# A change to a kernel

A Trainium2 kernel in raw Bass. Each change is traced through the code before it is run; then its result is given, and at the end why.

## The inputs

From the reference program:

~~~python
D_MODEL = 2048
BATCH = 1
SEQ = 256
DEPTH = 1
CHUNK = 64
N_META = 16
MIX_WIDTH = D_MODEL
LRU_WIDTH = MIX_WIDTH // 2
LRU_BLOCKS = 8
LRU_BLOCK_W = LRU_WIDTH // LRU_BLOCKS
CONV_W = 4
LRU_C = 8.0
ATT_HEADS = 8
ATT_QK_DIM = (MIX_WIDTH - LRU_WIDTH) // (2 * ATT_HEADS)
ATT_V_DIM = 2 * ATT_QK_DIM
ATT_WIDTH = ATT_HEADS * ATT_V_DIM
QK_WIDTH = ATT_HEADS * 2 * ATT_QK_DIM
IN_PROJ_WIDTH = 2 * LRU_WIDTH + 2 * QK_WIDTH + ATT_WIDTH
Q_BLOCK = 128
N_GROUPS = 4
EXPERTS_PER_GROUP = 4
N_EXPERTS = N_GROUPS * EXPERTS_PER_GROUP
TOP_K_INNER = 2
D_EXPERT = 512
RMS_EPS = 1e-6
kernel_name = "hybrid_rglru_diffattn_hmoe_block"
_drawn_inputs = setup_inputs
def setup_inputs(seed: int = 0) -> dict:
    key = jax.random.key(seed)
    ks = jax.random.split(key, 28)
    f32 = jnp.float32
    def nrm(k, shape, scale):
        return jax.random.normal(k, shape, f32) * scale
    rad = jax.random.uniform(ks[10], (DEPTH, LRU_WIDTH), f32, 0.9, 0.999)
    s = rad ** (1.0 / LRU_C)
    lru_a_param = jnp.log(s) - jnp.log1p(-s)
    return {
        "x": nrm(ks[0], (BATCH, SEQ, D_MODEL), 1.0),
        "meta_tokens": nrm(ks[1], (N_META, D_MODEL), 1.0),
        "norm1_g": 1.0 + nrm(ks[2], (DEPTH, D_MODEL), 0.02),
        "w_in": nrm(ks[3], (DEPTH, D_MODEL, IN_PROJ_WIDTH), D_MODEL ** -0.5),
        "conv_w": nrm(ks[4], (DEPTH, CONV_W, LRU_WIDTH), CONV_W ** -0.5),
        "conv_b": nrm(ks[5], (DEPTH, LRU_WIDTH), 0.02),
        "gate_a_w": nrm(ks[6], (DEPTH, LRU_BLOCKS, LRU_BLOCK_W, LRU_BLOCK_W), LRU_BLOCK_W ** -0.5),
        "gate_a_b": nrm(ks[7], (DEPTH, LRU_WIDTH), 0.02),
        "gate_x_w": nrm(ks[8], (DEPTH, LRU_BLOCKS, LRU_BLOCK_W, LRU_BLOCK_W), LRU_BLOCK_W ** -0.5),
        "gate_x_b": nrm(ks[9], (DEPTH, LRU_WIDTH), 0.02),
        "lru_a_param": lru_a_param,
        "lambda_q1": nrm(ks[11], (DEPTH, ATT_QK_DIM), 0.1),
        "lambda_k1": nrm(ks[12], (DEPTH, ATT_QK_DIM), 0.1),
        "lambda_q2": nrm(ks[13], (DEPTH, ATT_QK_DIM), 0.1),
        "lambda_k2": nrm(ks[14], (DEPTH, ATT_QK_DIM), 0.1),
        "subln_g": 1.0 + nrm(ks[15], (DEPTH, ATT_V_DIM), 0.02),
        "w_out": nrm(ks[16], (DEPTH, MIX_WIDTH, D_MODEL), MIX_WIDTH ** -0.5),
        "norm2_g": 1.0 + nrm(ks[17], (DEPTH, D_MODEL), 0.02),
        "router_g_w": nrm(ks[18], (DEPTH, D_MODEL, N_GROUPS), D_MODEL ** -0.5),
        "router_g_b": nrm(ks[19], (DEPTH, N_GROUPS), 0.01),
        "router_e_w": nrm(ks[20], (DEPTH, D_MODEL, N_EXPERTS), D_MODEL ** -0.5),
        "router_e_b": nrm(ks[21], (DEPTH, N_EXPERTS), 0.01),
        "exp_w_gate": nrm(ks[22], (DEPTH, N_EXPERTS, D_MODEL, D_EXPERT), D_MODEL ** -0.5),
        "exp_w_up": nrm(ks[23], (DEPTH, N_EXPERTS, D_MODEL, D_EXPERT), D_MODEL ** -0.5),
        "exp_w_down": nrm(ks[24], (DEPTH, N_EXPERTS, D_EXPERT, D_MODEL), D_EXPERT ** -0.5),
        "final_norm_g": 1.0 + nrm(ks[25], (D_MODEL,), 0.02),
    }
def setup_inputs(seed=0):
    import zlib
    import numpy as np
    out = dict(_drawn_inputs(seed))
    spreads = {}
    factors = {'gate_a_b': 8.0,
     'gate_x_b': 8.0,
     'subln_g': 3.583,
     'norm2_g': 3.93,
     'router_g_b': 8.0,
     'router_e_b': 8.0,
     'final_norm_g': 2.721}
    for name, (base, spread) in spreads.items():
        noise = np.random.default_rng([zlib.crc32(name.encode()), seed]).standard_normal(out[name].shape)
        drawn = base * np.exp(spread * noise) if base else spread * noise
        out[name] = __import__('jax').numpy.asarray(drawn.astype(out[name].dtype))
    for name, factor in factors.items():
        out[name] = (out[name] * factor).astype(out[name].dtype)
    return out
~~~

## The kernel

This version passes the check below. Parts that the changes do not touch are left out, as marked.

~~~python
from contextlib import ExitStack
import concourse.bass as bass
from concourse import mybir
P = 128
D = 2048
KC = D // P
TX = 256
NM = 16
T = NM + TX
NT = TX // P
HEADS = 8
DH = 64
# ... lines 13 to 25 left out
PW = 2 * F
# ... lines 27 to 34 left out
N_QKV = 3 * HEADS
N_LRU = 2 * LB
N_OUT = D // P
LRU0 = N_QKV
OUT0 = N_QKV + N_LRU
N_CHUNKS = OUT0 + N_OUT
QKV_RING = 3
TURN_BANKS = 6
RING = 4
# ... lines 44 to 52 left out
def ds(start, size):
    return bass.ds(start, size)
class Steps:
    def __init__(self, eng, sem):
        self.eng, self.sem, self.base, self.k = eng, sem, 0, 0
# ... lines 58 to 67 left out
def looped(eng, steps, first, count, body, per_body, ticks=None):
# ... lines 69 to 78 left out
def build(nc, x, meta_tokens, norm1_g, w_in, conv_w, conv_b, gate_a_w, gate_a_b, gate_x_w, gate_x_b,
          lru_a_param, lambda_q1, lambda_k1, lambda_q2, lambda_k2, subln_g, w_out, norm2_g,
          router_g_w, router_g_b, router_e_w, router_e_b, exp_w_gate, exp_w_up, exp_w_down,
          final_norm_g, out):
    with ExitStack() as ctx:
        ctx.enter_context(nc.allow_non_contiguous_dma("small parameter loads"))
        def sem(name):
            return ctx.enter_context(nc.semaphore(name))
# ... lines 87 to 99 left out
            return nc.alloc_sbuf_tensor_at(name, shape, dt, offset=offset), offset, offset + n
        def region(start, end, *parts):
            o = start
            got = []
            for name, shape, dt in parts:
                t, _, o = place(name, shape, dt, o)
                got.append(t)
            assert o <= end, (parts[-1][0], o, end)
            return got
        h_res, _, _ = place("h_res", [P, NT, D], F32)
        mix_hi, MIX, _ = place("mix_hi", [P, KC, TX], F32R)
# ... lines 111 to 119 stand in the diff
        for s in range(RING):
            t, o, _ = place(f"raw{s}", [P, KC, P], F32)
            raw.append(t)
            w_lo.append(place(f"w_lo{s}", [P, KC, P], F32R, o)[0])
            w_hi.append(place(f"w_hi{s}", [P, KC, P], F32R)[0])
        STAGE_END = base[0]
        WREG = base[0]
        m_raw, m_lo, m_hi = [], [], []
        SLOT_BYTES = 4 * PW
        for n in range(SLOTS):
            here = None if n < SLOTS - 2 else STAGE + 2 * SLOT_BYTES * (n - (SLOTS - 2))
            t, o, _ = place(f"m_raw{n}", [P, PW], F32, here)
            m_raw.append(t)
            m_lo.append(place(f"m_lo{n}", [P, PW], F32R, o)[0])
            m_hi.append(place(f"m_hi{n}", [P, PW], F32R, None if here is None else here + SLOT_BYTES)[0])
        WREG_END = base[0]
        hn_lo, hn_hi, gu_sb, th, h_f, h_hl, sel, ident_r, rt, back, gates, tok = region(
            STAGE + 4 * SLOT_BYTES, STAGE_END, ("hn_lo", [P, NT, KC, P], F32R), ("hn_hi", [P, NT, KC, P], F32R),
            ("gu_sb", [P, 2, F], F32), ("th", [P, FC, C], F32), ("h_f", [P, FC, C], F32),
# ... lines 139 to 145 stand in the diff
            ("q_t", [P, TX], F32), ("k_t", [P, T], F32), ("v_t", [P, T], F32), ("v_tm", [P, NT, P], F32),
            ("v_meta", [NM, P], F32), ("s_sb", [P, 2, SW], F32), ("a_sb", [P, SW], F32),
            ("at_x", [P, NT, TX], F32), ("at_m", [NM, TX], F32), ("o_sb", [P, NT, P], F32),
            ("u_pad", [P, CONVW - 1 + T], F32), ("yg_t", [P, 2, TX], F32), ("xc", [P, T], F32),
            ("th_ri", [P, 2, T], F32), ("a_t", [P, T], F32), ("tg", [P, T], F32),
            ("lr1", [P, T], F32), ("lr2", [P, T], F32), ("lr3", [P, T], F32), ("gl1", [P, 2, TX], F32),
            ("gl2", [P, 2, TX], F32), ("hs_t", [P, 2, T], F32), ("g_w", [P, 2, 2, P], F32), ("lru_f", [P, TX], F32), ("junk_a", [P, NT, P], F32))
        yout, fgain = region(WREG, WREG_END, ("yout", [P, NT, D], F32), ("fgain", [P, D], F32))
        def small(name, shape, dt=F32):
            return place(name, shape, dt)[0]
        ident = small("ident", [P, P])
# ... lines 157 to 162 left out
        rw = small("rw", [P, KC, NG + NE])
# ... lines 164 to 172 left out
        stat = small("stat", [P, 96])
# ... lines 174 to 176 left out
        h_s = [small(f"h_s{i}", [P, NT, P]) for i in range(2)]
        h_tt = [small(f"h_t{i}", [P, TX]) for i in range(2)]
        sg = small("sg", [P, 1])
        ps = ctx.enter_context(nc.psum_tensor("ps", [P, 8, 512], F32))
# ... lines 181 to 184 left out
        wg_rows = exp_w_gate[0].rearrange("e (p c) f -> e p (c f)", c=KC)
        wu_rows = exp_w_up[0].rearrange("e (p c) f -> e p (c f)", c=KC)
# ... lines 187 to 191 left out
        raw_in = [sem(f"raw_in{i}") for i in range(RING)]
# ... lines 193 to 201 left out
        hi_ready, lo_ready, chunk_done, acc_out = sem("hi_ready"), sem("lo_ready"), sem("chunk_done"), sem("acc_out")
        v_turned, v_out = sem("v_turned"), sem("v_out")
        scores_done, biased = sem("scores_done"), sem("biased")
        max_ready, probs_ready, a_ready = sem("max_ready"), sem("probs_ready"), sem("a_ready")
        a_turned, a_out = sem("a_turned"), sem("a_out")
        o_done, o_sq, o_ms, o_rstd, o_out, o_turned = (sem("o_done"), sem("o_sq"), sem("o_ms"), sem("o_rstd"),
                                                       sem("o_out"), sem("o_turned"))
        mix_hi_ready, mix_lo_ready = sem("mix_hi_ready"), sem("mix_lo_ready")
        xc_ready, gates_done, th_ri_ready, ix_ready, at_ready = (
            sem("xc_ready"), sem("gates_done"), sem("th_ri_ready"), sem("ix_ready"), sem("at_ready"))
        q_ready, sqrt_ready, scanned, lru_ready = sem("q_ready"), sem("sqrt_ready"), sem("scanned"), sem("lru_ready")
        gelu_in, gelu_th, gelu_ready = sem("gelu_in"), sem("gelu_th"), sem("gelu_ready")
        o_back, h_ready, h_kept, h_turned, h_t_ready, logits_done = (
# ... lines 215 to 221 stand in the diff
        members, ranks_done, sel_ready, tab_ready = (
            sem("members"), sem("ranks_done"), sem("sel_ready"), sem("tab_ready"))
        m_hi_ready, m_lo_dve, m_lo_pool = sem("m_hi_ready"), sem("m_lo_dve"), sem("m_lo_pool")
        part_used, gathered, listed, x_rows_left, x_rows_right = (
            sem("part_used"), sem("gathered"), sem("listed"), sem("x_rows_left"), sem("x_rows_right"))
        x_turned, x_even, x_odd = sem("x_turned"), sem("x_even"), sem("x_odd")
        g_copied, u_copied, g_turned, u_turned, th_ready = (
            sem("g_copied"), sem("u_copied"), sem("g_turned"), sem("u_turned"), sem("th_ready"))
        gated = sem("gated")
        h_f_ready, h_hi_ready, h_ready_e = sem("h_f_ready"), sem("h_hi_ready"), sem("h_ready_e")
        tok_ready, back_ready = sem("tok_ready"), sem("back_ready")
# ... lines 233 to 235 left out
        def chunk_use(n_slot, phase, i):
            before = {"qkv": 0, "lru": HEADS, "out": HEADS + N_LRU // RING}[phase]
            if n_slot == RING - 1 and phase != "qkv":
# ... lines 239 to 249 left out
        HRS, YSQ, YRS = 36, 38, 40
# ... lines 251 to 253 left out
        def qkv_src(h, j):
            return w_in_rows[:, :, ds(2 * LW + j * 1024 + h * P, P)]
        def lru_src(g, j):
            return w_in_rows[:, :, ds(j * LW + g * P, P)]
        block = ctx.enter_context(nc.Block())
        @block.sync
        def _(sp_e):
            eng = sp_e
            eng.dma_start(metan[:, :], meta_tokens).then_inc(x_in[2], 16)
            eng.dma_start(h_res[:, 0, :], x_rows[:, 0, :]).then_inc(x_in[0], 16)
            eng.dma_start(h_res[:, 1, :], x_rows[:, 1, :]).then_inc(x_in[1], 16)
            def load_qkv(h, j, first=False):
                n = 3 * h + j
                if not is0(h):
                    eng.wait_ge(chunk_done, n - QKV_RING + 1)
                eng.dma_start(raw[j][:, :, :], qkv_src(h, j)).then_inc(raw_in[j], 16)
            for j in range(3):
                load_qkv(0, j)
                if j == 0:
                    for r, src in ((ROW_G1, norm1_g[0].rearrange("(c p) -> c p", p=P)),
                                   (ROW_G2, norm2_g[0].rearrange("(c p) -> c p", p=P)),
# ... lines 275 to 281 left out
            for k, lam in enumerate((lambda_q1, lambda_q2, lambda_k1, lambda_k2)):
                eng.dma_start(lam_in[:, k, :], lam.partition_broadcast(P)).then_inc(misc_in, 16)
            eng.dma_start(rw[:, :, 0:NG], router_g_w[0].rearrange("(c p) g -> p c g", p=P)).then_inc(misc_in, 16)
            eng.dma_start(rw[:, :, NG:], router_e_w[0].rearrange("(c p) g -> p c g", p=P)).then_inc(misc_in, 16)
            eng.dma_start(rb[:, 0:NG], router_g_b.partition_broadcast(P)).then_inc(misc_in, 16)
            eng.dma_start(rb[:, NG:], router_e_b.partition_broadcast(P)).then_inc(misc_in, 16)
# ... lines 288 to 290 left out
            def load_lru(i):
                for s in range(RING):
                    if is0(i):
                        if s < QKV_RING:
                            eng.wait_ge(chunk_done, LRU0 - QKV_RING + s + 1)
                    else:
                        eng.wait_ge(chunk_done, LRU0 + RING * i + s - RING + 1)
                    eng.dma_start(raw[s][:, :, :], lru_src(2 * i + s // 2, s % 2)).then_inc(raw_in[s], 16)
                    if s % 2 == 0:
# ... lines 300 to 302 left out
                        eng.dma_start(g_w[:, s // 2, 0, :], gate_a_w[0, ds(g, 1)].rearrange("g i j -> i (g j)"))\
                           .then_inc(gates_in[s // 2], 16)
                        eng.dma_start(g_w[:, s // 2, 1, :], gate_x_w[0, ds(g, 1)].rearrange("g i j -> i (g j)"))\
# ... lines 306 to 308 left out
                load_lru(i)
            def load_out(m, s):
                eng.wait_ge(chunk_done, OUT0 + m - RING + 1)
                eng.dma_start(raw[s][:, :, :], w_out_rows[:, :, ds(m * P, P)]).then_inc(raw_in[s], 16)
            def load_part(e, s):
                if s < 16:
                    rows = (wg_rows if s < 8 else wu_rows)[ds(e, 1), :, (s % 8) * PW:(s % 8 + 1) * PW]
                else:
                    rows = wd_rows[ds(e, 1), (s - 16) // 2, :, (s % 2) * PW:(s % 2 + 1) * PW]
                eng.dma_start(m_raw[s % SLOTS][:, :], rows.rearrange("e p n -> (e p) n")).then_inc(slot_in[s % SLOTS], 16)
            for s in range(RING):
# ... lines 320 to 339 stand in the diff
            def load_unit(k, e):
                for s in range(PARTS):
                    eng.wait_ge(part_used, PARTS * k + s - SLOTS + 1)
                    load_part(e, s)
            with eng.Fori(1, NE) as k:
                load_unit(k, k)
            eng.wait_ge(tab_ready, 1)
            units = eng.value_load(tab_i[0:1, N_TAB:N_TAB + 1], min_val=NE, max_val=NE + MORE)
            with eng.Fori(NE, NE + MORE) as k:
                with eng.If(units > k):
                    e = eng.value_load(tab_i[0:1, ds(k - NE, 1)], min_val=0, max_val=NE - 1)
# ... lines 351 to 353 left out
            eng.dma_start(fgain[:, :], final_norm_g.partition_broadcast(P)).then_inc(fgain_in, 16)
            for t in range(NT):
                for j in range(2):
                    eng.wait_ge(yout_ready, 2 * t + j + 1)
                    cs = slice(j * D // 2, (j + 1) * D // 2)
# ... lines 359 to 361 left out
        def _(eng):
# ... lines 363 to 419 left out
                step.done(eng.tensor_scalar(gl1[:, b, :], gl1[:, b, :], 0.044715, 1.0, ALU.mult, ALU.add))
                eng.tensor_tensor(gl1[:, b, :], gl1[:, b, :], yg, ALU.mult).then_inc(gelu_in, 1)
                eng.wait_ge(gelu_th, g + 1)
                apart(eng)
                step.done(eng.tensor_scalar(gl2[:, b, :], gl2[:, b, :], 1.0, 0.5, ALU.add, ALU.mult))
                eng.tensor_tensor(gl1[:, b, :], gl2[:, b, :], yg, ALU.mult).then_inc(gelu_ready, 1)
            def lru_pair(i):
                lru(i, 0)
                lru(i, 1)
            lru_pair(0)
# ... lines 430 to 446 stand in the diff
                eng.tensor_tensor(m_lo[n][:, :], m_raw[n][:, :], m_hi[n][:, :].bitcast(F32), ALU.subtract)\
                   .then_inc(m_lo_pool, 1)
            def unit(k):
                for s in POOL_PARTS:
                    m_low(k, s)
            unit(0)
            with eng.Fori(1, NE) as k:
                unit(k)
            eng.wait_ge(tab_ready, 1)
            units = eng.value_load(tab_i[0:1, N_TAB:N_TAB + 1], min_val=NE, max_val=NE + MORE)
# ... lines 457 to 464 left out
        def _(eng):
            step = Steps(eng, act_step)
            for t in range(NT):
                eng.wait_ge(x_in[t], 16)
                eng.activation(junk[:, :], h_res[:, t, :], ACT.Square, accum_out=stat[:, SQ + t:SQ + t + 1])\
                   .then_inc(sq_ready, 1)
                eng.wait_ge(sq_ready, t + 1)
            def hi(n, s, use):
                eng.wait_ge(raw_in[s], 16 * use)
                eng.activation(w_hi[s][:, :, :], raw[s][:, :, :], ACT.Copy).then_inc(hi_ready, 1)
            hi(0, 0, 1)
            eng.wait_ge(rstd_ready, 2)
            eng.activation(xn[:, 1, :], h_res[:, 1, :], ACT.Copy, scale=stat[:, RSTD + 1:RSTD + 2]).then_inc(xn1_ready, 1)
            eng.wait_ge(cols_ready, 1)
            for c in range(KC):
                eng.wait_ge(xt_turned, c + 1)
                eng.activation(xt_hi[:, c, :], ps[:, 1 + c % TURN_BANKS, 0:T], ACT.Copy,
                               scale=col[:, ROW_G1 + c:ROW_G1 + c + 1]).then_inc(xt_hi_ready, 1)
# ... lines 483 to 494 left out
            def mix_high(h):
                eng.wait_ge(o_turned, h + 1)
                eng.activation(mix_hi[:, ds(LB + h, 1), :].rearrange("p a t -> p (a t)"), ps[:, 6, 0:TX], ACT.Copy,
                               scale=sg[:, 0:1]).then_inc(mix_hi_ready, 1)
# ... lines 499 to 506 left out
            def qkv(h):
# ... lines 508 to 510 left out
                eng.wait_ge(chunk_done, n + 1)
                eng.activation(q_t[:, :], ps[:, 0, 0:TX], ACT.Copy).then_inc(acc_out, 1)
                if not is0(h):
                    o_squares(h - 1)
                eng.wait_ge(chunk_done, n + 2)
                eng.activation(k_t[:, :], ps[:, 1, 0:T], ACT.Copy).then_inc(acc_out, 1)
# ... lines 517 to 521 left out
                eng.wait_ge(chunk_done, n + 3)
                eng.activation(v_t[:, :], ps[:, 2, 0:T], ACT.Copy).then_inc(acc_out, 1)
# ... lines 524 to 526 left out
            def gelu_tanh(g, b):
                eng.wait_ge(gelu_in, g + 1)
                eng.activation(gl2[:, b, :], gl1[:, b, :], ACT.Tanh, scale=0.7978845608028654).then_inc(gelu_th, 1)
            def mix_lru(g):
                eng.wait_ge(lru_ready, g + 1)
                eng.activation(mix_hi[:, ds(g, 1), :].rearrange("p a t -> p (a t)"), lru_f[:, :], ACT.Copy)\
                   .then_inc(mix_hi_ready, 1)
            def lru(i, b):
# ... lines 535 to 547 left out
                eng.wait_ge(chunk_done, n + 1)
                at_least(eng, xc_ready, g)
                eng.activation(u_pad[:, CONVW - 1:], ps[:, 0, 0:T], ACT.Copy).then_inc(acc_out, 1)
# ... lines 551 to 555 left out
                for k in range(2):
                    eng.activation(th_ri[:, k, :], ps[:, 3 + k, 0:T], ACT.Tanh, bias=halfb[:, ds(k * LB + g, 1)],
                                   scale=0.5).then_inc(th_ri_ready, 1)
                eng.wait_ge(th_ri_ready, 2 * g + 1)
                at_least(eng, scanned, g)
                eng.activation(a_t[:, :], th_ri[:, 0, :], ACT.Exp, bias=sp[:, 6, ds(g, 1)], scale=sp[:, 6, ds(g, 1)])\
                   .then_inc(at_ready, 1)
                eng.activation(tg[:, :], th_ri[:, 0, :], ACT.Tanh, bias=sp[:, 7, ds(g, 1)], scale=sp[:, 7, ds(g, 1)])\
# ... lines 564 to 567 left out
                eng.activation(lr3[:, :], lr2[:, :], ACT.Sqrt, scale=0.25).then_inc(sqrt_ready, 1)
                if peeled and b == 0:
                    mix_high(HEADS - 1)
                eng.wait_ge(chunk_done, n + 2)
                at_least(eng, gelu_ready, g - 1)
                eng.activation(yg_t[:, b, :], ps[:, 1, 0:TX], ACT.Copy).then_inc(acc_out, 1)
# ... lines 574 to 580 left out
            def h_squares(m, b):
                eng.wait_ge(h_ready, m + 1)
                for t in range(NT):
                    eng.activation(ps[:, 7, (NT * b + t) * P:(NT * b + t + 1) * P], h_s[b][:, t, :], ACT.Square,
                                   accum_out=stat[:, ds(HSQ + t * N_OUT + m, 1)]).then_inc(h_sq, 1)
            def project(i, s, last=False):
                m = RING * i + s
                n = OUT0 + m
                eng.wait_ge(chunk_done, n + 1)
                at_least(eng, o_back, m - 1)
                eng.activation(o_t[s % 2][:, :], ps[:, s % 2, 0:TX], ACT.Copy).then_inc(acc_out, 1)
# ... lines 592 to 597 left out
            mix_lru(LB - 2)
            gelu_tanh(LB - 1, 1)
            hi(OUT0 + 2, 2, chunk_use(2, "out", 0))
            mix_lru(LB - 1)
            for s in range(RING):
                project(0, s)
            with eng.Fori(1, N_OUT // RING - 1) as i:
                for s in range(RING):
                    project(i, s)
            for s in range(RING):
                project(N_OUT // RING - 1, s, last=True)
# ... lines 609 to 616 stand in the diff
            eng.wait_ge(rt_max, 2)
            eng.activation(rt[:, 10, :, 1:2], rt[:, 10, :, 0:1], ACT.Exp).then_inc(rt_exp, 1)
            def m_high(k, *parts):
                for s in parts:
                    eng.wait_ge(slot_in[s % SLOTS], 16 * (PARTS // SLOTS * k + s // SLOTS + 1))
                    eng.activation(m_hi[s % SLOTS][:, :], m_raw[s % SLOTS][:, :], ACT.Copy).then_inc(m_hi_ready, 1)
            def y_high(k):
                eng.wait_ge(part_used, PARTS * k)
                for j in range(2):
                    eng.activation(y_hi[:, 2 * j:2 * j + 2, :], ps[:, 3 + 2 * j:5 + 2 * j, :], ACT.Copy)\
                       .then_inc(y_hi_ready, 1)
            def x_rows_out(k):
                eng.wait_ge(gathered, k + 1)
                at_least(eng, x_turned, 4 * k)
                eng.activation(x_s[:, 0:D // 2].rearrange("p (b n) -> p b n", b=2), ps[:, 3:5, :], ACT.Copy)\
                   .then_inc(x_rows_left, 1)
            def x_out(k, j):
                eng.wait_ge(x_turned, 4 * k + j + 1)
                eng.activation(x_hl[:, 4 * j:4 * j + 4, :, :].rearrange("p c h s -> p (c h s)"), ps[:, 7, :], ACT.Copy)\
                   .then_inc(x_even, 1)
            def unit(k):
                if not is0(k):
                    m_high(k, *range(0, 6))
                    y_high(k)
                    m_high(k, 6, 7)
                m_high(k, *range(8, 14))
                eng.wait_ge(part_used, PARTS * k + 8)
                eng.activation(gu_sb[:, 0, :], ps[:, 0, :], ACT.Copy).then_inc(g_copied, 1)
                m_high(k, *range(14, 18))
                eng.wait_ge(g_turned, k + 1)
                eng.activation(th[:, :, :].rearrange("p f c -> p (f c)"), ps[:, 2, 0:FC * C], ACT.Tanh, scale=0.5)\
                   .then_inc(th_ready, 1)
                x_rows_out(k + 1)
                m_high(k, *range(18, 21))
                eng.wait_ge(part_used, PARTS * k + 16)
                eng.activation(gu_sb[:, 1, :], ps[:, 1, :], ACT.Copy).then_inc(u_copied, 1)
                x_out(k + 1, 0)
                eng.wait_ge(h_f_ready, k + 1)
# ... lines 655 to 668 stand in the diff
            eng.wait_ge(tab_ready, 1)
            units = eng.value_load(tab_i[0:1, N_TAB:N_TAB + 1], min_val=NE, max_val=NE + MORE)
            with eng.Fori(NE, NE + MORE) as k:
                with eng.If(units > k):
                    unit(k)
            y_high(units)
            for t in range(NT):
                eng.wait_ge(added, 4 * units)
                apart(eng)
                eng.activation(yout[:, t, :], h_res[:, t, :], ACT.Square,
                               accum_out=stat[:, YSQ + t:YSQ + t + 1]).then_inc(y_sq, 1)
        @block.vector
        def _(eng):
# ... lines 682 to 685 left out
            step.done(eng.tensor_scalar(stat[0:NM, RSTD + 2:RSTD + 3], stat[0:NM, SQ + 2:SQ + 3], 1.0 / D, EPS,
                                        ALU.mult, ALU.add))
            eng.wait_ge(sq_ready, NT)
            eng.tensor_scalar(stat[:, RSTD:RSTD + 2], stat[:, SQ:SQ + 2], 1.0 / D, EPS, ALU.mult, ALU.add)\
# ... lines 690 to 695 left out
            eng.tensor_scalar(xn[:, 0, :], h_res[:, 0, :], stat[:, RSTD:RSTD + 1], None, ALU.mult).then_inc(xn_ready, 1)
            def lo(n, s):
                eng.wait_ge(hi_ready, n + 1)
                eng.tensor_tensor(w_lo[s][:, :, :], raw[s][:, :, :], w_hi[s][:, :, :].bitcast(F32), ALU.subtract)\
                   .then_inc(lo_ready, 1)
            lo(0, 0)
            for c in range(KC):
                eng.wait_ge(xt_hi_ready, c + 1)
                eng.wait_ge(cols_ready, 1)
                eng.scalar_tensor_tensor(out=xt_lo[:, c, :], in0=ps[:, 1 + c % TURN_BANKS, 0:T],
                                         scalar=col[:, ROW_G1 + c:ROW_G1 + c + 1],
                                         in1=xt_hi[:, c, :].bitcast(F32), op0=ALU.mult, op1=ALU.subtract)\
# ... lines 708 to 720 left out
            step.done(eng.tensor_tensor(stat[:, LAM:LAM + 1], stat[:, LP + 1:LP + 2], stat[:, LP:LP + 1], ALU.subtract))
# ... lines 722 to 746 left out
            def o_norm(h):
# ... lines 748 to 751 left out
                eng.tensor_tensor(o_sb[:, :, :], ps[:, 7, TX:2 * TX].rearrange("p (t d) -> p t d", t=NT),
                                  stat[:, ORS:ORS + NT].unsqueeze(2).to_broadcast([P, NT, P]), ALU.mult)\
                   .then_inc(o_out, 1)
            def softmax_in(h):
                step.done(eng.tensor_scalar(bias[:, :], bias[:, :], 0.5, None, ALU.mult))
                eng.wait_ge(scores_done, h + 1)
                eng.scalar_tensor_tensor(out=s_sb[:, :, :], in0=ps[:, 3:5, 0:SW], scalar=DH ** -0.5,
                                         in1=bias[:, :].unsqueeze(1).to_broadcast([P, 2, SW]), op0=ALU.mult,
# ... lines 760 to 777 left out
            def mix_low(h):
                eng.wait_ge(mix_hi_ready, h + 1)
                eng.scalar_tensor_tensor(out=mix_lo[:, ds(LB + h, 1), :].rearrange("p a t -> p (a t)"),
                                         in0=ps[:, 6, 0:TX], scalar=sg[:, 0:1],
                                         in1=mix_hi[:, ds(LB + h, 1), :].rearrange("p a t -> p (a t)").bitcast(F32),
                                         op0=ALU.mult, op1=ALU.subtract).then_inc(mix_lo_ready, 1)
# ... lines 784 to 798 left out
            def finish(g, b):
                eng.wait_ge(gelu_ready, g + 1)
                eng.wait_ge(mix_lo_ready, HEADS + g)
                eng.tensor_tensor(lru_f[:, :], hs_t[:, b, NM:T], gl1[:, b, :], ALU.mult).then_inc(lru_ready, 1)
            def mix_lru_low(g):
                eng.wait_ge(mix_hi_ready, HEADS + g + 1)
                eng.tensor_tensor(mix_lo[:, ds(g, 1), :].rearrange("p a t -> p (a t)"), lru_f[:, :],
                                  mix_hi[:, ds(g, 1), :].rearrange("p a t -> p (a t)").bitcast(F32),
                                  ALU.subtract).then_inc(mix_lo_ready, 1)
            def lru(i, b):
# ... lines 809 to 817 left out
                for k in range(CONVW):
                    src = u_pad[:, CONVW - 1 - k:CONVW - 1 - k + T]
                    tap = col[:, ds(ROW_CW + k * LB + g, 1)]
                    if k == 0:
                        step.done(eng.tensor_scalar(xc[:, :], src, tap, col[:, ds(ROW_CB + g, 1)], ALU.mult, ALU.add))
# ... lines 823 to 830 left out
                else:
                    lo(n + 2, (s + 2) % RING)
                if not peeled:
                    mix_lru_low(g - 2)
                lo(n + 3, (s + 3) % RING)
# ... lines 836 to 859 left out
            lo(OUT0 + 2, 2)
            def residual(m, b):
                eng.wait_ge(o_back, m + 1)
                at_least(eng, h_kept, m - 1)
                at_least(eng, h_sq, 2 * (m - 1))
                at_least(eng, h_turned, m - 1)
                eng.tensor_tensor(h_s[b][:, :, :], ps[:, 3, 0:TX].rearrange("p (t d) -> p t d", t=NT),
                                  h_res[:, :, ds(m * P, P)], ALU.add).then_inc(h_ready, 1)
                eng.wait_ge(h_turned, m + 1)
                at_least(eng, logits_done, m - 1)
                eng.tensor_scalar(h_tt[b][:, :], ps[:, 4, 0:TX], col[:, ds(ROW_G2 + m, 1)], None, ALU.mult)\
                   .then_inc(h_t_ready, 1)
            def project(i, s, last=False):
                m = RING * i + s
                if not (is0(i) and s == 0):
                    residual(m - 1, (s - 1) % 2)
                if not (last and s >= 2) and not (is0(i) and s == 0):
                    lo(OUT0 + m + 2, (s + 2) % RING)
            for s in range(RING):
                project(0, s)
            with eng.Fori(1, N_OUT // RING - 1) as i:
                for s in range(RING):
                    project(i, s)
            for s in range(RING):
                project(N_OUT // RING - 1, s, last=True)
            residual(N_OUT - 1, 1)
            eng.wait_ge(h_sq, 2 * N_OUT)
            step.done(eng.tensor_reduce(stat[:, HRS:HRS + NT],
                                        stat[:, HSQ:HSQ + NT * N_OUT].rearrange("p (t m) -> p t m", t=NT), AX.X, ALU.add))
            eng.tensor_scalar(stat[:, HRS:HRS + NT], stat[:, HRS:HRS + NT], 1.0 / D, EPS, ALU.mult, ALU.add)\
               .then_inc(h_ms, 1)
            eng.wait_ge(h_rstd, 1)
            eng.wait_ge(logits_done, N_OUT)
            lg = rt[:, 0, :, 0:NG]
            le = rt[:, 3, :, :]
            for t in range(NT):
                step.mark(eng.scalar_tensor_tensor(out=rt[:, 0, t, 0:NG], in0=ps[:, 5 + t, 0:NG],
                                                   scalar=stat[:, HRS + t:HRS + t + 1], in1=rb[:, 0:NG],
                                                   op0=ALU.mult, op1=ALU.add))
                step.mark(eng.scalar_tensor_tensor(out=rt[:, 3, t, :], in0=ps[:, 5 + t, NG:NG + NE],
                                                   scalar=stat[:, HRS + t:HRS + t + 1], in1=rb[:, NG:NG + NE],
                                                   op0=ALU.mult, op1=ALU.add))
            step.wait()
            prio = stat[:, 88:92].unsqueeze(1).to_broadcast([P, NT, 4])
            def first_max(v, m, hot, work):
                step.done(eng.tensor_reduce(m, v, AX.X, ALU.max))
                step.done(eng.tensor_tensor(work, v, m.to_broadcast([P, NT, 4]), ALU.is_equal))
                step.done(eng.tensor_tensor(work, work, prio, ALU.mult))
                step.done(eng.tensor_reduce(rt[:, 17, :, 0:1], work, AX.X, ALU.max))
                step.done(eng.tensor_tensor(hot, prio, rt[:, 17, :, 0:1].to_broadcast([P, NT, 4]), ALU.is_equal))
# ... lines 910 to 912 left out
            eng.tensor_tensor(rt[:, 1, :, 0:NG], lg, gmax.to_broadcast([P, NT, NG]), ALU.subtract).then_inc(rt_max, 1)
            for t in range(NT):
                step.mark(eng.tensor_tensor(rt[:, 7, t, :].rearrange("p (g j) -> p g j", g=NG),
                                            rt[:, 3, t, :].rearrange("p (g j) -> p g j", g=NG),
                                            rt[:, 5, t, 0:NG].unsqueeze(2).to_broadcast([P, NG, EPG]), ALU.mult))
# ... lines 918 to 927 left out
                                               op0=ALU.mult, op1=ALU.add))
            first_max(rt[:, 13, :, 0:EPG], m2, hot2, rt[:, 6, :, 0:EPG])
            eng.tensor_tensor(rt[:, 10, :, 0:1], m2, m1, ALU.subtract).then_inc(rt_max, 1)
            for t in range(NT):
                for k, hot in ((14, 9), (15, 11)):
                    step.mark(eng.tensor_tensor(rt[:, k, t, :].rearrange("p (g j) -> p g j", g=NG),
                                                rt[:, 5, t, 0:NG].unsqueeze(2).to_broadcast([P, NG, EPG]),
                                                rt[:, hot, t, 0:EPG].unsqueeze(1).to_broadcast([P, NG, EPG]),
                                                ALU.mult))
            step.wait()
# ... lines 938 to 943 stand in the diff
                                               scalar=1.0, in1=member, op0=ALU.add, op1=ALU.mult))
            step.done(eng.tensor_scalar(rank, rank, -1.0, None, ALU.add))
            for t in range(NT):
                for side in (0, 3):
                    step.mark(eng.tensor_scalar(sel[:, t, side * C:(side + 1) * C], slot_no[:, :], -1.0, None,
                                                ALU.is_equal))
            n_over = (TX // C - 1) * NE
            w = rt[:, :, :, :].rearrange("p a b c -> p (a b c)")
            totals = w[:, 5 * n_over:5 * n_over + NE]
            step.mark(eng.tensor_copy(totals, ps[:, 4, 0:NE]))
            step.wait()
            def select(e, first):
                for t in range(NT):
                    eng.tensor_scalar(sel[:, t, C:3 * C].rearrange("p (a s) -> p a s", a=2),
                                      slot_no[:, :].unsqueeze(1).to_broadcast([P, 2, C]), first,
                                      rank[:, t, ds(e, 1)], ALU.add, ALU.is_equal).then_inc(sel_ready, 1)
            def list_out(k):
                eng.wait_ge(listed, k + 1)
                at_least(eng, back_ready, k)
                eng.tensor_copy(tok[:, :], ps[:, 7, 0:1]).then_inc(tok_ready, 1)
            def turn_back_list(k):
                eng.wait_ge(tok_ready, k + 1)
                eng.tensor_scalar(back[:, :], tok_no[:, :], tok[:, 0:1], None, ALU.is_equal).then_inc(back_ready, 1)
            def x_rows_out(k):
                eng.wait_ge(gathered, k + 1)
                at_least(eng, x_turned, 4 * k)
                eng.tensor_copy(x_s[:, D // 2:].rearrange("p (b n) -> p b n", b=2), ps[:, 5:7, :])\
                   .then_inc(x_rows_right, 1)
            def x_out(k, j):
                eng.wait_ge(x_turned, 4 * k + j + 1)
                eng.tensor_copy(x_hl[:, 4 * j:4 * j + 4, :, :].rearrange("p c h s -> p (c h s)"), ps[:, 0, :])\
# ... lines 975 to 990 stand in the diff
                    eng.wait_ge(m_hi_ready, PARTS * k + s + 1)
                    eng.tensor_tensor(m_lo[n][:, :], m_raw[n][:, :], m_hi[n][:, :].bitcast(F32), ALU.subtract)\
                       .then_inc(m_lo_dve, 1)
            def y_low(k):
                for j in range(2):
                    eng.wait_ge(y_hi_ready, 2 * k + j + 1)
                    eng.tensor_tensor(y_lo[:, 2 * j:2 * j + 2, :], ps[:, 3 + 2 * j:5 + 2 * j, :],
                                      y_hi[:, 2 * j:2 * j + 2, :].bitcast(F32), ALU.subtract).then_inc(y_lo_ready, 1)
            def add(k, t):
                for j in range(2):
                    eng.wait_ge(combined, 4 * k + 2 * t + j + 1)
                    h = h_res[:, t, j * D // 2:(j + 1) * D // 2].rearrange("p (b n) -> p b n", b=2)
                    eng.scalar_tensor_tensor(out=h, in0=ps[:, 3 + 2 * j:5 + 2 * j, :], scalar=gates[:, t, ds(k, 1)],
# ... lines 1004 to 1051 left out
            def unit(k, following):
# ... lines 1053 to 1078 left out
                eng.tensor_tensor(h_hl[:, :, 1, :], h_f[:, :, :], h_hl[:, :, 0, :].bitcast(F32), ALU.subtract)\
# ... lines 1080 to 1095 left out
            with eng.Fori(NE, NE + MORE) as k:
                with eng.If(units > k):
                    expert = eng.value_load(tab_i[0:1, ds(k - NE, 1)], min_val=0, max_val=NE - 1)
                    eng.tensor_copy(gates[:, :, ds(k, 1)], gates[:, :, ds(expert, 1)]).then_inc(gates_kept, 1)
                    eng.wait_ge(gates_kept, k - NE + 1)
                    expert = eng.value_load(tab_i[0:1, ds(k - NE + 2, 1)], min_val=0, max_val=NE - 1)
                    unit(k, lambda: select(expert, tab[:, 1, ds(k - NE + 2, 1)]))
# ... lines 1103 to 1106 left out
            for t in range(NT):
                eng.wait_ge(y_sq, t + 1)
                eng.tensor_scalar(stat[:, YRS + t:YRS + t + 1], stat[:, YSQ + t:YSQ + t + 1], 1.0 / D, EPS, ALU.mult, ALU.add)\
                   .then_inc(y_ms, 1)
            eng.wait_ge(fgain_in, 16)
            for t in range(NT):
                eng.wait_ge(y_rstd, t + 1)
                for j in range(2):
                    cs = slice(j * D // 2, (j + 1) * D // 2)
                    eng.scalar_tensor_tensor(out=yout[:, t, cs], in0=h_res[:, t, cs],
# ... lines 1117 to 1119 left out
        def _(eng):
# ... lines 1121 to 1123 left out
            def products(s, acc, act_hi, act_lo, t0, k, c):
# ... lines 1125 to 1127 left out
                return eng.matmul(o, w_lo[s][:, c, :], act_hi[:, c, t0:], start=False, stop=(k == KC - 1),
# ... lines 1129 to 1132 left out
            for c in range(KC + LAG):
                if c < KC:
# ... lines 1135 to 1145 left out
            ins.then_inc(chunk_done, 1)
            def chunk(n, s, acc, act_hi, act_lo, t0, extras=(), order=range(KC), ready=None, freed=2):
# ... lines 1148 to 1155 left out
                ins.then_inc(chunk_done, 1)
            def turn_v(h):
                eng.wait_ge(acc_out, 3 * h + 3)
                if not is0(h):
                    eng.wait_ge(mix_lo_ready, h)
# ... lines 1161 to 1233 left out
            def turn_back(m, b):
                eng.wait_ge(acc_out, OUT0 + m + 1)
# ... lines 1236 to 1239 left out
            def turn_h(m, b):
                eng.wait_ge(h_ready, m + 1)
                at_least(eng, h_t_ready, m)
                for t in range(NT):
                    ins = eng.transpose(ps[:, 4, t * P:(t + 1) * P], h_s[b][:, t, :], ident[:, :])
                ins.then_inc(h_turned, 1)
            def logits(m, b, last=False):
                eng.wait_ge(h_t_ready, m + 1)
                for t in range(NT):
                    ins = eng.matmul(ps[:, 5 + t, 0:NG + NE], h_tt[b][:, t * P:(t + 1) * P],
                                     rw[:, ds(m, 1), :].rearrange("p a e -> p (a e)"), start=is0(m), stop=last,
                                     skip_group_check=True)
                ins.then_inc(logits_done, 1)
            heads_first = list(range(LB, KC)) + list(range(LB))
            def mix_ready(c):
                k = HEADS + c + 1 if c < LB else c - LB + 1
                eng.wait_ge(mix_hi_ready, k)
                eng.wait_ge(mix_lo_ready, k)
            def project(i, s):
                m = RING * i + s
# ... lines 1260 to 1264 left out
                chunk(OUT0 + m, s, s % 2, mix_hi, mix_lo, 0, extras=extras, order=heads_first)
            eng.wait_ge(lo_ready, OUT0 + 1)
            eng.wait_ge(acc_out, OUT0 - 1)
# ... lines 1268 to 1270 left out
            eng.wait_ge(lo_ready, OUT0 + 2)
            eng.wait_ge(acc_out, OUT0)
            for k, c in enumerate(heads_first[:KC // 2]):
                products(1, 1, mix_hi, mix_lo, 0, k, c)
            mix_ready(heads_first[-1])
            products(0, 0, mix_hi, mix_lo, 0, KC - 1, heads_first[-1]).then_inc(chunk_done, 1)
            for k, c in list(enumerate(heads_first))[KC // 2:]:
                if k == KC // 2 + 2:
                    turn_back(0, 0)
                if k == KC - 3:
                    turn_h(0, 0)
                ins = products(1, 1, mix_hi, mix_lo, 0, k, c)
            ins.then_inc(chunk_done, 1)
            logits(0, 0)
            for s in range(2, RING):
                project(0, s)
            with eng.Fori(1, N_OUT // RING) as i:
                for s in range(RING):
                    project(i, s)
            turn_back(N_OUT - 1, 1)
            turn_h(N_OUT - 1, 1)
            logits(N_OUT - 1, 1, last=True)
# ... lines 1293 to 1299 left out
            def gather(k):
                at_least(eng, added, 4 * (k - 1))
                for j in range(4):
                    for part, c0 in ((hn_hi, 2 * C), (hn_lo, 0)):
                        for t in range(NT):
                            ins = eng.matmul(ps[:, 3 + j, :], sel[:, t, c0:c0 + P],
                                             part[:, t, 4 * j:4 * j + 4, :].rearrange("p c q -> p (c q)"),
                                             start=(part is hn_hi and t == 0), stop=(part is hn_lo and t == NT - 1))
# ... lines 1308 to 1340 left out
            def hidden(k, acc, parts):
                for s in parts:
                    split_ready(k, s)
                    n = s % SLOTS
                    for c in range(2):
                        kc = 2 * (s % 8) + c
                        for w in (m_hi, m_lo):
                            ins = eng.matmul(ps[:, acc, :], x_hl[:, kc, :, :], w[n][:, c * F:(c + 1) * F],
                                             start=(kc == 0 and w is m_hi), stop=(kc == KC - 1 and w is m_lo))
# ... lines 1350 to 1355 left out
            def unit(k):
# ... lines 1357 to 1371 left out
                eng.wait_ge(tok_ready, k + 2)
# ... lines 1373 to 1381 left out
                    f = (s - 16) // 2
                    split_ready(k, s)
                    for b in range(2):
                        for w in (m_hi, m_lo):
                            ins = eng.matmul(ps[:, 3 + 2 * (s % 2) + b, :], h_hl[:, f, :, :],
                                             w[s % SLOTS][:, b * F:(b + 1) * F],
                                             start=(f == 0 and w is m_hi), stop=(f == FC - 1 and w is m_lo))
                    ins.then_inc(part_used, 1)
            eng.wait_ge(sel_ready, NT)
            lists(0)
            eng.wait_ge(hn_hi_ready, NT)
# ... lines 1393 to 1398 stand in the diff
            with eng.Fori(1, NE) as k:
                unit(k)
            eng.wait_ge(tab_ready, 1)
            units = eng.value_load(tab_i[0:1, N_TAB:N_TAB + 1], min_val=NE, max_val=NE + MORE)
            with eng.Fori(NE, NE + MORE) as k:
                with eng.If(units > k):
                    unit(k)
            final = eng.value_load(tab_i[0:1, N_TAB + 1:N_TAB + 2], min_val=NE - 1, max_val=NE + MORE - 1)
            combine(final, 0)
            combine(final, 1)
    return nc
_INS = ["x", "meta_tokens", "norm1_g", "w_in", "conv_w", "conv_b", "gate_a_w", "gate_a_b", "gate_x_w", "gate_x_b",
        "lru_a_param", "lambda_q1", "lambda_k1", "lambda_q2", "lambda_k2", "subln_g", "w_out", "norm2_g",
        "router_g_w", "router_g_b", "router_e_w", "router_e_b", "exp_w_gate", "exp_w_up", "exp_w_down",
        "final_norm_g"]
def kernel(**inputs):
# ... lines 1415 to 1423 left out
    out = nc.dram_tensor("out", (1, TX, D), F32, kind="ExternalOutput").ap()
# ... lines 1425 to 1427 left out
~~~

## The check

Each version is built for the chip and then run in the instruction-level simulator with its race detector on. The run must end, and the outputs must be finite and agree with the reference within bounds. A version can fail by a data race, a semaphore race, a deadlock, NaN or inf, wrong values, a read of memory that it has not written, or a refusal by the build. The simulator fills memory that was never written with NaN and refuses most reads of bytes that still belong to an earlier tile.

## Change 1, to the kernel above

~~~diff
--- before.py
+++ after.py
@@ -111,9 +111,7 @@
         mix_lo, _, MIX_END = place("mix_lo", [P, KC, TX], F32R)
         x_s, x_hl, y_hi, y_lo = region(MIX, MIX_END, ("x_s", [P, D], F32R), ("x_hl", [P, KC, 2, C], F32R),
                                        ("y_hi", [P, 4, F], F32R), ("y_lo", [P, 4, F], F32R))
-        hnf_0, = region(MIX + 3 * 4 * D, MIX_END, ("hnf_0", [P, KC, P], F32))
-        hnf_1, = region(MIX, MIX_END, ("hnf_1", [P, KC, P], F32))
-        hnf = [hnf_0, hnf_1]
+        hn_0, = region(MIX + 3 * 4 * D, MIX_END, ("hn_0", [P, KC, P], F32))
         xn, metan, junk = region(MIX, MIX_END, ("xn", [P, NT, D], F32), ("metan", [NM, D], F32), ("junk", [P, D], F32))
         STAGE = base[0]
         raw, w_lo, w_hi = [], [], []
@@ -139,7 +137,7 @@
             ("h_hl", [P, FC, 2, C], F32R), ("sel", [P, NT, 4 * C], F32R), ("ident_r", [P, P], F32R),
             ("rt", [P, 20, NT, NE], F32), ("back", [P, TX], F32R), ("gates", [P, NT, NE + MORE], F32),
             ("tok", [P, 1], F32))
-        g2b, = region(STAGE + 6 * SLOT_BYTES, STAGE + 8 * SLOT_BYTES, ("g2b", [P, D], F32))
+        g2b, hg = region(WREG + 14 * SLOT_BYTES, WREG_END, ("g2b", [P, D], F32), ("hg", [P, NT, D], F32))
         (xt_hi, xt_lo, q_t, k_t, v_t, v_tm, v_meta, s_sb, a_sb, at_x, at_m, o_sb, u_pad, yg_t, xc, th_ri, a_t, tg,
          lr1, lr2, lr3, gl1, gl2, hs_t, g_w, lru_f, junk_a) = region(
             WREG, WREG_END, ("xt_hi", [P, KC, T], F32R), ("xt_lo", [P, KC, T], F32R),
@@ -215,7 +213,6 @@
             sem("o_back"), sem("h_ready"), sem("h_kept"), sem("h_turned"), sem("h_t_ready"), sem("logits_done"))
         h_sq = sem("h_sq")
         h_ms, h_rstd, hn_scaled, g2b_in = sem("h_ms"), sem("h_rstd"), sem("hn_scaled"), sem("g2b_in")
-        hn_full = [sem("hn_full0"), sem("hn_full1")]
         hn_hi_ready, hn_lo_ready = sem("hn_hi_ready"), sem("hn_lo_ready")
         ident_r_ready = sem("ident_r_ready")
         rt_max, rt_exp = sem("rt_max"), sem("rt_exp")
@@ -320,20 +317,25 @@
                 load_out(s, s)
             eng.wait_ge(mix_hi_ready, KC)
             eng.wait_ge(mix_lo_ready, KC)
+            eng.dma_start(g2b[:, :], norm2_g[0].partition_broadcast(P)).then_inc(g2b_in, 16)
             for s in range(RING):
                 load_out(RING + s, s)
-                load_part(0, 2 * s)
-                load_part(0, 2 * s + 1)
-            load_part(0, 8)
-            load_part(0, 9)
+                for j in (2 * s, 2 * s + 1):
+                    if j < 7:
+                        load_part(0, j)
             for i in range(2, N_OUT // RING):
                 for s in range(RING):
                     load_out(RING * i + s, s)
             eng.wait_ge(chunk_done, OUT0 + N_OUT - RING + 1)
             load_part(0, 10)
             load_part(0, 11)
-            eng.wait_ge(chunk_done, OUT0 + N_OUT - RING + 2)
-            eng.dma_start(g2b[:, :], norm2_g[0].partition_broadcast(P)).then_inc(g2b_in, 16)
+            eng.wait_ge(h_kept, N_OUT)
+            load_part(0, 7)
+            eng.wait_ge(hn_scaled, 1)
+            eng.wait_ge(hn_hi_ready, NT)
+            eng.wait_ge(hn_lo_ready, NT)
+            load_part(0, 8)
+            load_part(0, 9)
             for s in range(SLOTS, PARTS):
                 eng.wait_ge(part_used, s - SLOTS + 1)
                 load_part(0, s)
@@ -430,17 +432,21 @@
             looped(eng, step, 1, LB // 2 - 1, lru_pair, 6)
             def keep(m, b):
                 eng.wait_ge(h_ready, m + 1)
+                eng.tensor_tensor(hg[:, :, ds(m * P, P)], h_s[b][:, :, :],
+                                  g2b[:, ds(m * P, P)].unsqueeze(1).to_broadcast([P, NT, P]), ALU.mult)
                 eng.tensor_copy(h_res[:, :, ds(m * P, P)], h_s[b][:, :, :]).then_inc(h_kept, 1)
+            eng.wait_ge(mix_hi_ready, KC)
+            eng.wait_ge(mix_lo_ready, KC)
+            eng.wait_ge(g2b_in, 16)
             with eng.Fori(0, N_OUT // 2) as i:
                 for b in range(2):
                     keep(2 * i + b, b)
             eng.wait_ge(h_ms, 1)
             eng.tensor_tensor(stat[:, HRS:HRS + NT], stat[:, HRS:HRS + NT], stat[:, NH:NH + NT], ALU.pow)\
                .then_inc(h_rstd, 1)
-            eng.wait_ge(g2b_in, 16)
             eng.wait_ge(hn_scaled, 1)
-            eng.tensor_tensor(hnf[0][:, :, :], hnf[0][:, :, :], g2b[:, :].rearrange("p (q c) -> p c q", c=KC), ALU.mult)\
-               .then_inc(hn_full[0], 1)
+            eng.tensor_tensor(hn_lo[:, 0, :, :], hn_0[:, :, :], hn_hi[:, 0, :, :].bitcast(F32), ALU.subtract)\
+               .then_inc(hn_lo_ready, 1)
             def m_low(k, s):
                 eng.wait_ge(m_hi_ready, PARTS * k + s + 1)
                 n = s % SLOTS
@@ -609,8 +615,12 @@
             h_squares(N_OUT - 1, 1)
             eng.wait_ge(h_rstd, 1)
             eng.wait_ge(h_kept, N_OUT)
-            eng.activation(hnf[0][:, :, :], h_res[:, 0, :].rearrange("p (q c) -> p c q", c=KC), ACT.Copy,
-                           scale=stat[:, HRS:HRS + 1]).then_inc(hn_scaled, 1)
+            def normed(out, t, signal):
+                eng.activation(out, hg[:, t, :].rearrange("p (q c) -> p c q", c=KC), ACT.Copy,
+                               scale=stat[:, HRS + t:HRS + t + 1]).then_inc(signal, 1)
+            normed(hn_hi[:, 0, :, :], 0, hn_hi_ready)
+            normed(hn_0[:, :, :], 0, hn_scaled)
+            normed(hn_hi[:, 1, :, :], 1, hn_hi_ready)
             eng.activation(ident_r[:, :], ident[:, :], ACT.Copy).then_inc(ident_r_ready, 1)
             eng.wait_ge(rt_max, 1)
             eng.activation(rt[:, 2, :, 0:NG], rt[:, 1, :, 0:NG], ACT.Exp).then_inc(rt_exp, 1)
@@ -655,14 +665,11 @@
                 eng.activation(h_hl[:, :, 0, :], h_f[:, :, :], ACT.Copy).then_inc(h_hi_ready, 1)
                 x_out(k + 1, 2)
                 m_high(k, 21, 22, 23)
-            m_high(0, 0, 1)
-            for t in range(NT):
-                eng.wait_ge(hn_full[t], 1)
-                eng.activation(hn_hi[:, t, :, :], hnf[t][:, :, :], ACT.Copy).then_inc(hn_hi_ready, 1)
-                m_high(0, *((2, 3), (4, 5, 6, 7))[t])
+            m_high(0, *range(0, 5))
             x_rows_out(0)
             x_out(0, 0)
             x_out(0, 2)
+            m_high(0, 5, 6, 7)
             unit(0)
             with eng.Fori(1, NE) as k:
                 unit(k)
@@ -938,6 +945,10 @@
             member = rt[:, 16, :, :]
             eng.tensor_tensor(member, rt[:, 14, :, :], rt[:, 15, :, :], ALU.add).then_inc(members, 1)
             eng.wait_ge(members, 1)
+            eng.wait_ge(hn_hi_ready, NT)
+            eng.scalar_tensor_tensor(out=hn_lo[:, 1, :, :], in0=hg[:, 1, :].rearrange("p (q c) -> p c q", c=KC),
+                                     scalar=stat[:, HRS + 1:HRS + 2], in1=hn_hi[:, 1, :, :].bitcast(F32),
+                                     op0=ALU.mult, op1=ALU.subtract).then_inc(hn_lo_ready, 1)
             eng.wait_ge(ranks_done, 1)
             rank = rt[:, 19, :, :]
             step.done(eng.scalar_tensor_tensor(out=rank, in0=ps[:, 3, 0:NT * NE].rearrange("p (t e) -> p t e", t=NT),
@@ -975,16 +986,7 @@
                    .then_inc(x_odd, 1)
             zero = stat[:, 92:93]
             select(0, zero)
-            eng.wait_ge(g2b_in, 16)
-            eng.scalar_tensor_tensor(out=hnf[1][:, :, :], in0=h_res[:, 1, :].rearrange("p (q c) -> p c q", c=KC),
-                                     scalar=stat[:, HRS + 1:HRS + 2], in1=g2b[:, :].rearrange("p (q c) -> p c q", c=KC),
-                                     op0=ALU.mult, op1=ALU.mult).then_inc(hn_full[1], 1)
             list_out(0)
-            for t in range(NT):
-                eng.wait_ge(hn_hi_ready, t + 1)
-                eng.wait_ge(hn_full[1], 1)
-                eng.tensor_tensor(hn_lo[:, t, :, :], hnf[t][:, :, :], hn_hi[:, t, :, :].bitcast(F32), ALU.subtract)\
-                   .then_inc(hn_lo_ready, 1)
             def m_low(k, *parts):
                 for s in parts:
                     n = s % SLOTS
@@ -1393,6 +1395,7 @@
             eng.wait_ge(hn_lo_ready, NT)
             gather(0)
             eng.wait_ge(ident_r_ready, 1)
+            eng.wait_ge(tok_ready, 1)
             for j in range(4):
                 turn_x(0, j)
             unit(0)
~~~

### Trace

1. Hunks, in order.
 - `hnf_0`/`hnf_1` go; `hn_0` stays at MIX+24576.
 - `g2b` moves from STAGE to WREG+14*SLOT_BYTES, followed by a new `hg` [P,NT,D].
 - Semaphores `hn_full` go.
 - SP: the `g2b` DMA moves ahead of the second round of `load_out`; parts 0–6 load there, 10 and 11 as before, 7 after `h_kept`, 8 and 9 after the `hn_*` semaphores.
 - Pool: `keep` also writes `hg`; three new waits precede it; Pool writes `hn_lo[:,0]`.
 - ACT: three `normed` calls; `m_high(0, 0..4)`, then x work, then `m_high(0,5,6,7)`.
 - DVE: writes `hn_lo[:,1]` after `members`; its old hnf/lo block goes.
 - PE: `wait_ge(tok_ready, 1)` before `turn_x(0, j)`.

2. Space. Parts 0–11 are loaded before `range(SLOTS, PARTS)`, so SLOTS is 12, and ten slots of 8192 bytes (raw plus hi) lie in WREG: 81920 bytes. `g2b` starts at 14*4096 = 57344 and ends at 65536; `hg` takes 2*2048*4 = 16384 and ends at 81920. The assert `o <= end` holds with equality. So `g2b` is exactly slot 7, and `hg` is slots 8 and 9. `hn_0` ends at 24576+8192 = 32768, which is MIX_END.

3. Does the early `g2b` DMA hit live mixer buffers? Summing the WREG list, 57344–65536 covers most of lr1, all of lr2, lr3, gl1 and gl2, and the start of hs_t; `hg` covers the rest of hs_t, g_w, lru_f and junk_a. The DMA follows `wait_ge(mix_hi_ready, KC)` and `wait_ge(mix_lo_ready, KC)`, 16 each: 8 heads and 8 groups. The last `mix_lru_low` reads lru_f after `finish`, which read hs_t and gl1 after `gelu_ready`, hence after gl2. g_w feeds gate matmuls whose results reach hs_t. junk_a belongs to head squares, which precede the head mixes. Pool repeats both waits before its first `hg` write, so the buffers are dead on that engine's side as well.

4. Could those Pool waits block? The mixes need Pool's gelu work, which is issued before them in `lru_pair`. The DMA needs SP past `load_out(s, s)` and the same two mix waits. No cycle appears: DVE's `residual` waits `h_kept` only from m-1 on, and Pool gets there once the mixes finish.

5. `keep` operands: out [P,2,128], `h_s[b]` [P,2,128], `g2b[:, ds(m*P,P)].unsqueeze(1).to_broadcast([P,NT,P])`; all SBUF fp32, legal for Pool. For i=0, m is 0 and 1; for i=7, 14 and 15, so all 2048 columns of `hg` are written. Only the second instruction, the h_res copy, increments `h_kept`. Does that cover the first? The Trainium skill describes GPSIMD as strict FIFO per Q7 core, with an instruction complete only when all eight cores are done; a core starts N+1 after its share of N, so completion of the copy implies the `hg` write. There is no Pool-to-Pool read of `hg`.

6. ACT waits `h_rstd` and `h_kept, N_OUT` before `normed`, so `hg` and HRS are complete. Output [P,KC,P] and `hg[:, t, :].rearrange("p (q c) -> p c q", c=KC)` match the old layout. The value is (h*g2)*rstd instead of (h*rstd)*g2, a rounding difference only. Destination `hn_hi` lies on raw2/w_hi2, idle once the last project fed the norm.

7. Pool reads `hn_hi[:, 0]` and `hn_0` on `hn_scaled >= 1`. `normed(hn_hi[:,0])` is issued just before `normed(hn_0)` on ACT, a strict FIFO engine by the skill; the later completion covers it. `hn_lo[:,0]` lies on raw1, idle. The old overlap of `g2b` with `hn_lo[:,1]` is gone.

8. DVE: after `members`, `wait_ge(hn_hi_ready, NT)` needs both ACT writes, which precede ACT's `wait_ge(rt_max, 1)`, so DVE cannot be starved. In0 `hg[:,1]`, scalar HRS+1 and in1 are SBUF, with mult then subtract: legal. `hn_lo_ready` now receives one from Pool and one from DVE; every shown wait is for NT = 2, the total, so either order means both.

9. Slot reuse. Part 7 overwrites `g2b` after `h_kept = 16`: the last Pool reader is done. Parts 8 and 9 overwrite `hg`: readers are the ACT copies (`hn_hi_ready` 2, `hn_scaled` 1) and the DVE op (`hn_lo_ready` 2). `m_hi[7]` lies on the second half of `g2b`, and ACT writes it only after `slot_in[7]`, hence after the same wait. Closed by the three SP waits.

10. `hn_0` shares bytes with y_lo. y_low(0) follows `y_hi_ready`, which follows `part_used`, from PE, which waited `hn_lo_ready` NT, including Pool's read. x_s no longer overlaps any buffer of the second norm.

11. Removed order: DVE formerly did `list_out(0)`, reading `ps[:, 7, 0:1]`, before raising `hn_lo_ready`, so PE's `turn_x` into bank 7 came later. Now `hn_lo_ready` precedes `list_out`. Collision? `eng.wait_ge(tok_ready, 1)` stands before the turns, and `tok_ready` is raised by that copy. gather(0) uses banks 3–6; DVE reads of ranks (bank 3) and totals (bank 4) precede `select`, and PE waits `sel_ready, NT`. Bank order holds.

12. Slot order on ACT: 0–4, 5–7, then unit(0) from 8; `m_hi_ready` counts still equal s+1. Does moving 5, 6, 7 behind `x_out(0, 2)` make a cycle? ACT there needs `gathered`, then three turns, which need DVE's `x_rows_out(0)`. If DVE did `m_low(0, 5…)` before that, it would hang. DVE's opening order lies in the omitted lines 1004–1095 and cannot be settled; Pool's `m_low` blocks nothing in the turns. The printed turn chain needs no slot above 4.

13. SP reaching part 8 needs `hn_lo_ready`, which needs none of parts 7–9; unit(0) on ACT waits slot 8 later. No cycle. Hidden uses of `hnf` cannot be excluded, though every printed use is replaced.

14. Weighing: no certain fault. The riskiest new access is parts 7–9 landing on `g2b` and `hg`, closed by `h_kept`, `hn_scaled`, `hn_hi_ready` and `hn_lo_ready`; the bank 7 hazard is closed by `tok_ready`. The residual risk is a hang from the moved `m_high(0,5,6,7)` through unseen DVE order. The forecast is a pass.

Verdict before the run: it passes the check (chance of passing: 77 in 100).

### Result

The version passed the check.

## Why change 1 passed

A near version failed with a data race:

~~~text
PsumBankConflict: PSUM bank conflict (core 0): PE WRITE(ps) and the earlier DVE READ(ps) both use PSUM bank 7, partitions 0-31, and nothing orders them: the earlier instruction is DVE instruction #418 and engine PE is only synchronized with DVE instructions through #417.
Prior Instruction I-2677 : DVE TensorCopy wait:S[listed]>=1 out=[dt.float32@tok_119_set:[[1, 128], [1, 1]]] in=[dt.float32@ps_set+3584:[[4096, 128], [1, 1]]]  update:S[tok_ready]++1
[cut]
~~~

From that version to this one:

~~~diff
--- before.py
+++ after.py
@@ -1396,4 +1396,5 @@
             gather(0)
             eng.wait_ge(ident_r_ready, 1)
+            eng.wait_ge(tok_ready, 1)
             for j in range(4):
                 turn_x(0, j)
~~~

The place where the near version broke is PSUM bank 7. `list_out(0)` reads `ps[:, 7, 0:1]` on DVE. In the kernel before the change, DVE issued it ahead of every `hn_lo_ready` increment, so PE's `eng.wait_ge(hn_lo_ready, NT)` also ordered that read before the turns.

The change raises `hn_lo_ready` once on Pool and once on DVE ahead of `select(0, zero)`, so that cover is gone. The line that restores it is `eng.wait_ge(tok_ready, 1)` before `turn_x(0, j)`: the increment sits on the copy out of bank 7.

The near version differs by that line alone. Its message names `DVE TensorCopy wait:S[listed]>=1`, which updates `tok_ready`, as #418, with PE synchronized only through #417. #417 is likely the second `select` instruction, covered by `sel_ready`. The printed part of the message does not name the PE instruction; it is likely the first `turn_x`, since `x_out(k, 0)` reads bank 7.

The deciding rule is the message's, and the Trainium skill's PSUM page agrees: two engines may not use one bank and quadrant at once, and such overlap raises an error and can corrupt the read. A chip was not run.

The other reuse, `g2b` and `hg` under parts 7 to 9, is held by SP's waits on `h_kept`, `hn_scaled`, `hn_hi_ready` and `hn_lo_ready`.

The trace in hindsight. The forecast was right. Step 11 decided it: it found the lost order on bank 7 and the `tok_ready` wait that replaces it, which the near run confirms. One count is false: step 9, "the three SP waits"; SP has four there, `h_kept`, `hn_scaled`, `hn_hi_ready` and `hn_lo_ready`, as step 14 lists. Step 11 took `turn_x`'s use of bank 7 from lines not printed, and step 12 left DVE's opening order open for the same reason; the pass settles in the simulator that moving parts 5, 6 and 7 makes no hang, and step 13's doubt about left-over `hnf` uses. Steps 5 and 7 infer completion from same-engine issue order; the pass does not settle that for a chip.

To carry over. When a change moves a semaphore's increments to an earlier point or another engine, list what else the old increment ordered by queue position, PSUM reads included, and check that each such access is still covered, for instance by a wait on its own increment or, for a compute access, on that of a later compute instruction of its engine.
